# A change to a kernel

A Trainium2 kernel in Tile. Each change is traced through the code before it is run; then its result is given, and at the end why.

## The inputs

From the reference program:

~~~python
D_MODEL = 1024
BATCH = 1
SEQ = 256
DEPTH = 1
GLA_HEADS = 4
GLA_DK = D_MODEL // 2
GLA_DV = D_MODEL
GLA_DKH = GLA_DK // GLA_HEADS
GLA_DVH = GLA_DV // GLA_HEADS
GATE_RANK = 16
GATE_TAU = 16.0
CHUNK = 64
CONV_DIM = D_MODEL
CONV_WIDTH = 3
IN_SIZES = (GLA_DK, GLA_DK, GLA_DV, GATE_RANK, GLA_DV, CONV_DIM, CONV_DIM, CONV_DIM, D_MODEL, D_MODEL)
IN_COLS = sum(IN_SIZES)
IN_SPLITS = tuple(int(s) for s in np.cumsum(IN_SIZES)[:-1])
N_GROUPS = 8
EXPERTS_PER_GROUP = 8
N_EXPERTS = N_GROUPS * EXPERTS_PER_GROUP
TOP_K = 2
D_EXPERT = D_MODEL // 2
MOE_BLOCK = 256
EPS = 1e-6
kernel_name = "hybrid_gla_shortconv_hiermoe_adaln"
_drawn_inputs = setup_inputs
def setup_inputs(seed: int = 0) -> dict:
    key = jax.random.key(seed)
    ks = jax.random.split(key, 24)
    D, L = D_MODEL, DEPTH
    def nrm(k, shape, scale):
        return jax.random.normal(k, shape, jnp.float32) * scale
    return {
        "x": nrm(ks[0], (BATCH, SEQ, D), 1.0),
        "c": nrm(ks[1], (BATCH, D), 1.0),
        "mod_w": nrm(ks[2], (L, D, 6 * D), 0.5 * D ** -0.5),
        "mod_b": nrm(ks[3], (L, 6 * D), 0.02),
        "norm1_g": 1.0 + nrm(ks[4], (L, D), 0.02),
        "w_in": nrm(ks[5], (L, D, IN_COLS), D ** -0.5),
        "gate_w2": nrm(ks[6], (L, GATE_RANK, GLA_DK), GATE_RANK ** -0.5),
        "gate_b": nrm(ks[7], (L, GLA_DK), 0.1),
        "gla_norm_g": 1.0 + nrm(ks[8], (L, GLA_DV), 0.02),
        "conv_w": nrm(ks[9], (L, CONV_WIDTH, CONV_DIM), CONV_WIDTH ** -0.5),
        "w_gla_out": nrm(ks[10], (L, GLA_DV, D), GLA_DV ** -0.5),
        "w_conv_out": nrm(ks[11], (L, CONV_DIM, D), CONV_DIM ** -0.5),
        "w_out": nrm(ks[12], (L, D, D), D ** -0.5),
        "norm2_g": 1.0 + nrm(ks[13], (L, D), 0.02),
        "router_group_w": nrm(ks[14], (L, D, N_GROUPS), D ** -0.5),
        "router_group_b": nrm(ks[15], (L, N_GROUPS), 0.01),
        "router_expert_w": nrm(ks[16], (L, D, N_EXPERTS), D ** -0.5),
        "router_expert_b": nrm(ks[17], (L, N_EXPERTS), 0.01),
        "expert_w1": nrm(ks[18], (L, N_EXPERTS, D, D_EXPERT), D ** -0.5),
        "expert_w3": nrm(ks[19], (L, N_EXPERTS, D, D_EXPERT), D ** -0.5),
        "expert_w2": nrm(ks[20], (L, N_EXPERTS, D_EXPERT, D), D_EXPERT ** -0.5),
        "final_norm_g": 1.0 + nrm(ks[21], (D,), 0.02),
    }
def setup_inputs(seed=0):
    import zlib
    import numpy as np
    out = dict(_drawn_inputs(seed))
    spreads = {}
    factors = {'norm1_g': 5.977,
     'gate_w2': 3.72,
     'gate_b': 8.0,
     'gla_norm_g': 64.0,
     'norm2_g': 24.999,
     'router_group_b': 64.0,
     'router_expert_b': 64.0,
     'final_norm_g': 7.704}
    for name, (base, spread) in spreads.items():
        noise = np.random.default_rng([zlib.crc32(name.encode()), seed]).standard_normal(out[name].shape)
        drawn = base * np.exp(spread * noise) if base else spread * noise
        out[name] = __import__('jax').numpy.asarray(drawn.astype(out[name].dtype))
    for name, factor in factors.items():
        out[name] = (out[name] * factor).astype(out[name].dtype)
    return out
~~~

## The kernel

This version passes the check below. Parts that the changes do not touch are left out, as marked.

~~~python
from contextlib import ExitStack
import concourse.bass as bass
import concourse.tile as tile
from concourse import mybir
from concourse._compat import with_exitstack
F32 = mybir.dt.float32
F32R = mybir.dt.float32r
BF = mybir.dt.bfloat16
I32 = mybir.dt.int32
U32 = mybir.dt.uint32
AF = mybir.ActivationFunctionType
OP = mybir.AluOpType
AX = mybir.AxisListType
D = 1024
KT = 8
TOK = 256
TT = 2
H = 4
NE = 64
CAP = 32
EPG = 4
NGRP = NE // EPG
NU = 12
NOV = 15
EPS = 1e-6
CB, CN1, CN2, CGG, CCW, CGB, NCOL = 0, 48, 56, 64, 72, 96, 100
class Stream:
    def __init__(self, nc, pool, units):
        self.nc, self.pool, self.units = nc, pool, units
        self.tiles, self.tags, self.n, self.late = {}, {}, 0, {}
    def free(self, tag):
        if self.n == len(self.units):
            return
        key, pieces = self.units[self.n]
        self.n += 1
        if key[0] == "rest":
            self.rest(key[1:])
            return self.free(tag)
        t = self.pool.tile([128, 4096], F32, name="unit", tag=tag)
        self.tiles[key], self.tags[key] = t, tag
        for dst, src, late in pieces:
            if late:
                self.late.setdefault(key, []).append((dst, src))
            else:
                self.nc.sync.dma_start(dst(t), src)
    def rest(self, key):
        for dst, src in self.late.pop(key):
            self.nc.sync.dma_start(dst(self.tiles[key]), src)
    def done(self, key, keep=False):
        tag = self.tags.pop(key)
        del self.tiles[key]
        if not keep:
            self.free(tag)
        return tag
@with_exitstack
def trunk_kernel(ctx: ExitStack, tc: tile.TileContext, xT: bass.AP, c: bass.AP, modw: bass.AP,
# ... lines 57 to 59 left out
    V, S, T, G = nc.vector, nc.scalar, nc.tensor, nc.gpsimd
    sm = ctx.enter_context(tc.tile_pool(name="sm", bufs=1))
    big = ctx.enter_context(tc.tile_pool(name="big", bufs=1))
    pm = ctx.enter_context(tc.tile_pool(name="pm", bufs=1, space=bass.MemoryType.PSUM))
    pz_cm = tc.tile_pool(name="pz", bufs=1, space=bass.MemoryType.PSUM)
# ... lines 65 to 68 left out
    def mt(*shape):
        i = mring[rot["m"] % len(mring)]
        rot["m"] += 1
        return pm.tile([128, *(shape or (512,))], F32, name="m", tag=f"M{i}")
    def zt(*shape):
        i = rot["z"] % 4
        rot["z"] += 1
        return pz.tile([128, *(shape or (2, TOK))], F32, name="z", tag=f"Z{i}")
    def bcast_rows(ap, n):
        return bass.AP(tensor=ap.tensor, offset=ap.offset, ap=[[0, 128], [1, n]])
    def fl(t):
        return t.rearrange("p a b -> p (a b)")
    def whole(src):
        return [(lambda t: t, src, False)]
    def quarters(src, late=()):
        return [(lambda t, i=i: t[:, 1024 * i:1024 * i + 1024], src[:, 1024 * i:1024 * i + 1024], i in late)
                for i in range(4)]
    worder = ["v0", "v1", "q", "k", "r0", "r1", "c0", "c1", "h0", "h1", "b0", "b1",
              "a0", "a1", "g0", "g1", "A0", "A1", "C0", "C1", "O0", "O1"]
    wpos = {n: i for i, n in enumerate(worder)}
    LATE = {"k": 4, "r1": 5, "c1": 6, "h1": 7, "b1": 8, "a0": 9, "a1": 10, "g0": 11}
    units = [(("m", i), quarters(modw[i])) for i in range(2)]
    units += [(("w", "v0"), quarters(win[0])), (("w", "q"), quarters(win[2], late=(2, 3)))]
    units += [(("m", i), quarters(modw[i])) for i in (2, 3)]
    units += [(("w", "v1"), quarters(win[1])), (("rest", "w", "q"), None)]
    for n in worder[3:]:
        units.append((("w", n), whole(win[wpos[n]])))
        if n in LATE:
            units.append((("m", LATE[n]), whole(modw[LATE[n]])))
    last = NGRP - 1
    for g in range(NGRP):
        for u in range(NU):
            if g < last or u < KT:
                units.append((("e", g, u), whole(ew[g, u])))
                continue
            hh, fp = (u - KT) // 2, (u - KT) % 2
            pieces = []
            for i in range(2):
# ... lines 107 to 112 left out
    def unit(*u):
        return st.tiles[u].rearrange("p (b k) -> p b k", b=4)
    xt = big.tile([128, 4, 1024], F32, name="xt", tag="T5")
# ... lines 116 to 121 left out
    colt = sm.tile([128, NCOL], F32, name="colt")
    S.dma_start(colt, cols)
    e11 = big.tile([128, 4096], F32, name="e11", tag="T11")
# ... lines 125 to 131 left out
    gt2 = sm.tile([128, 1024], F32, name="gt")
# ... lines 133 to 136 left out
    G.iota(jp, pattern=[[1, 128]], base=0, channel_multiplier=-1)
    onesf = sm.tile([128, 128], F32, name="onesf")
    V.memset(onesf, 1.0)
    epsc = sm.tile([128, 1], F32, name="epsc")
    V.memset(epsc, EPS)
    onec = onesf[:, 0:1]
    ident = sm.tile([128, 128], F32, name="ident")
    V.tensor_scalar(ident, jp, 0.0, None, op0=OP.is_equal)
    cmask = sm.tile([128, 128], I32, name="cmask")
    V.tensor_scalar(cmask, jp, 0.0, None, op0=OP.is_ge)
    V.memset(cmask[0:64, 64:128], 0)
    tri = sm.tile([128, 128], BF, name="tri")
    V.tensor_scalar(tri, jp, 0.0, None, op0=OP.is_gt)
    onesb = sm.tile([128, 128], BF, name="onesb")
    V.memset(onesb, 1.0)
    io = sm.tile([128, 128], F32, name="io")
    G.iota(io, pattern=[[1, 128]], base=0, channel_multiplier=0, allow_small_or_imprecise_dtypes=True)
    iog = sm.tile([128, NGRP + 4], F32, name="iog")
    G.iota(iog, pattern=[[128, NGRP + 4]], base=0, channel_multiplier=0,
           allow_small_or_imprecise_dtypes=True)
    G.memset(smask, 1.0)
    G.memset(smask.rearrange("p (c t) -> p c t", t=64)[:, :, 0:1], 0.0)
    modc = sm.tile([128, 48], F32, name="modc")
    dum = sm.tile([128, 1], F32, name="dum")
    S.activation(cB, cB, AF.Silu)
    S.activation(dum, epsc, AF.Sqrt)
    def mod_blk(i, b):
        V.scalar_tensor_tensor(scr, unit("m", i)[:, b], 1.0, cB, op0=OP.mult, op1=OP.mult,
                               accum_out=modc[:, 4 * i + b:4 * i + b + 1])
    def mod_done(i):
        s = slice(4 * i, 4 * i + 4)
        V.tensor_add(modc[:, s], modc[:, s], colt[:, CB + 4 * i:CB + 4 * i + 4])
        st.done(("m", i))
    def mod_unit(i):
        for b in range(4):
            mod_blk(i, b)
        mod_done(i)
    tmp = big.tile([128, 2, KT, TOK], F32, name="tmp", tag="T8")
    xnt, hf = tmp[:, 0], tmp[:, 1]
    A1 = sm.tile([128, KT], F32, name="A1")
    hhl = big.tile([128, 2, KT, TOK], F32R, name="hhl", tag="T4")
    hl = (hhl[:, 0], hhl[:, 1])
    def xnorm(i):
        s = slice(4 * i, 4 * i + 4)
        V.tensor_mul(xnt[:, s], xres[:, s], rstd1[:, None, :].to_broadcast([128, 4, TOK]))
    def h_a1(i):
        V.scalar_tensor_tensor(A1[:, 4 * i:4 * i + 4], modc[:, 8 * i:8 * i + 4], 1.0,
                               colt[:, CN1 + 4 * i:CN1 + 4 * i + 4], op0=OP.add, op1=OP.mult)
    def h_hi(k):
        cb = 8 * (k // 4) + 4 + k % 4
        V.tensor_scalar(hf[:, k], xnt[:, k], A1[:, k:k + 1], modc[:, cb:cb + 1], op0=OP.mult, op1=OP.add)
        S.copy(hl[0][:, k], hf[:, k])
    def h_lo(k):
        V.tensor_sub(hl[1][:, k], hf[:, k], hl[0][:, k].bitcast(F32))
# ... lines 191 to 193 left out
    ps = mt(2, 256)
    for tt in range(TT):
        for k in range(KT):
            T.matmul(ps[:, tt, 0:1], xnt[:, k, 128 * tt:128 * tt + 128], onec, start=(k == 0), stop=(k == KT - 1))
    rc = sm.tile([128, TT], F32, name="rc")
# ... lines 199 to 204 left out
    for tt in range(TT):
# ... lines 206 to 217 left out
    P = {}
    for b, (kind, n, i) in enumerate(items):
        P.setdefault(n if kind[0] not in "vq" else kind, b)
    sp = {}
    def split_h(b):
        if b >= len(items):
            return
        kind, n, i = items[b]
        if b % 2 == 0:
            sp[b // 2] = big.tile([128, 2, 2, 1024], F32R, name="sp", tag=f"T{6 + b // 2 % 2}")
        S.copy(sp[b // 2][:, b % 2, 0], unit("w", n)[:, i])
    def split_l(b):
        if b >= len(items):
            return
        kind, n, i = items[b]
        t = sp[b // 2][:, b % 2]
        V.tensor_sub(t[:, 1], unit("w", n)[:, i], t[:, 0].bitcast(F32))
        if i == 3:
            st.done(("w", n))
    PASSES = ((0, 0), (0, 1), (1, 0))
    def mm_blk(b, ps, rhs):
        t = sp[b // 2][:, b % 2].rearrange("p s (k m) -> p s k m", k=KT)
        n = 0
        for k in range(KT):
            for ws, rs in PASSES:
                T.matmul(ps, t[:, ws, k], rhs[rs][:, k], start=(n == 0), stop=(n == 23))
                n += 1
    def mm_q(b, kind, i, pq):
        t = sp[b // 2][:, b % 2].rearrange("p s (j k m) -> p s j k m", j=2, k=4)
        for j in range(2):
            for k in range(4):
                for n, (ws, rs) in enumerate(PASSES):
                    T.matmul(pq[i % 2][:, j], t[:, ws, j, k], hl[rs][:, k + 4 * (i // 2)],
                             start=(kind == "qA" and j == 0 and k == 0 and n == 0),
                             stop=(kind == "qB" and j == 1 and k == 3 and n == 2), skip_group_check=True)
    def mm_v(b, kk, pv):
        t = sp[b // 2][:, b % 2]
        for tt in range(TT):
            for n, (ws, rs) in enumerate(PASSES):
                for hh in range(2):
                    T.matmul(pv[tt][hh], hl[rs][:, kk, 128 * tt:128 * tt + 128],
                             t[:, ws, 512 * hh:512 * hh + 512],
                             start=(kk == 0 and n == 0), stop=(kk == 7 and n == 2))
# ... lines 261 to 274 left out
    def mod_h2():
        for b in range(2, 4):
            mod_blk(2, b)
        mod_done(2)
        h_a1(1)
        mod_unit(3)
        for k in range(4, 8):
            h_hi(k)
        for k in range(4, 8):
            h_lo(k)
    ga = big.tile([128, 4, H, TOK], F32, name="ga", tag="T9")
    gb = big.tile([128, 4, H, TOK], F32, name="gb", tag="T10")
    la, bb, eb, enb = (ga[:, i] for i in range(4))
    ekb, qt, kt_, ks = (gb[:, i] for i in range(4))
    rso = ekb
    decay = sm.tile([128, H, 4], F32, name="decay")
    b4 = bb.rearrange("p h (c t) -> p (h c) t", t=64)
    def gate0():
        ps = mt()
        for k in range(KT):
            j = k % 4
            T.matmul(ps[32 * j:32 * j + 32, :TOK], wgt[:, k], hf[:, k], start=(k < 4), stop=(k >= 4))
        S.copy(gdt, ps[:, :TOK])
    def gate1(i):
        ps = mt(2, TOK)
        for j in range(2):
            h = 2 * i + j
            T.matmul(ps[:, j], gw2t[:, 128 * h:128 * h + 128], gdt, start=True, stop=True)
        for j in range(2):
            h = 2 * i + j
            S.activation(la[:, h], ps[:, j], AF.Identity, bias=colt[:, CGB + h:CGB + h + 1])
    def gate2():
        S.activation(bb, la, AF.Abs)
        S.activation(bb, bb, AF.Exp, scale=-1.0)
    def gate3():
        S.activation(bb, bb, AF.Ln, bias=onec)
    def gate4():
        V.scalar_tensor_tensor(la, la, 0.0, bb, op0=OP.min, op1=OP.subtract)
        V.tensor_tensor_scan(fl(bb), smask, fl(la), 0.0, op0=OP.mult, op1=OP.add)
    def gate5():
        S.activation(eb, bb, AF.Exp, scale=1.0 / 16)
    def gate6():
        V.tensor_sub(ekb.rearrange("p h (c t) -> p (h c) t", t=64),
                     b4[:, :, 63:64].to_broadcast([128, 16, 64]), b4)
        S.activation(enb, bb, AF.Exp, scale=-1.0 / 16)
    def gate7():
        V.tensor_copy(decay, eb.rearrange("p h (c t) -> p h c t", t=64)[:, :, :, 63])
        S.activation(ekb, ekb, AF.Exp, scale=1.0 / 16)
    L = {}
    def gla_setup():
        g2 = big.tile([128, 4, 1024], F32, name="gc", tag="T11")
        L["kst"] = g2[:, 0].rearrange("p (t d) -> p t d", t=2)
        L["at"] = g2[:, 1].rearrange("p (t h i) -> p t h i", t=2, h=H)
        for ch, i in ((1, 2), (2, 3), (3, 0)):
            L["S", ch] = g2[:, i].rearrange("p (h d) -> p h d", h=H)
        V.memset(g2[:, 1], 0.0)
    def gla_kst():
        L["pk"] = []
        for tt in range(TT):
            ps = mt(H, 128)
            for h in range(H):
                T.transpose(ps[:, h], ks[:, h, 128 * tt:128 * tt + 128], ident)
            L["pk"].append(ps)
    def gla_kst2():
        for tt in range(TT):
            S.copy(L["kst"][:, tt], fl(L["pk"][tt]))
    def gla_attn():
        L["pa"] = []
        for tt in range(TT):
            s = slice(128 * tt, 128 * tt + 128)
            ps = mt(H, 128)
            for h in range(H):
                T.matmul(ps[:, h], kt_[:, h, s], qt[:, h, s], start=True, stop=True)
            L["pa"].append(ps)
    def gla_attn2(tt):
        V.copy_predicated(L["at"][:, tt], cmask[:, None, :].to_broadcast([128, H, 128]), L["pa"][tt])
    def gla_state(ch):
        tt, r = ch // 2, slice(64 * (ch % 2), 64 * (ch % 2) + 64)
        L["ps"] = []
        for hp in range(2):
            ps = mt(2, 256)
            for j in range(2):
                h = 2 * hp + j
                T.matmul(ps[:, j], L["kst"][r, tt, 128 * h:128 * h + 128],
                         L["v"][r, tt, 256 * h:256 * h + 256], start=True, stop=True)
            L["ps"].append(ps)
    def gla_state2(ch):
        new = L["S", ch + 1]
        for h in range(H):
            if ch == 0:
                S.copy(new[:, h], L["ps"][h // 2][:, h % 2])
            else:
                V.scalar_tensor_tensor(new[:, h], L["S", ch][:, h], decay[:, h, ch:ch + 1],
                                       L["ps"][h // 2][:, h % 2], op0=OP.mult, op1=OP.add)
    def gla_o(h):
        ps = mt(2, TOK)
        vt = L["v"]
        for a in range(2):
            f = 256 * h + 128 * a
            for tt in range(TT):
                s = slice(128 * tt, 128 * tt + 128)
                T.matmul(ps[:, a, s], vt[:, tt, f:f + 128], L["at"][:, tt, h],
                         start=(a == 0 and tt == 0), stop=False, skip_group_check=True)
            for ch in range(1, 4):
                s = slice(64 * ch, 64 * ch + 64)
                T.matmul(ps[:, a, s], L["S", ch][:, h, 128 * a:128 * a + 128], qt[:, h, s],
                         start=False, stop=(a == 1 and ch == 3), skip_group_check=True)
        L["po", h] = ps
    def gla_o2(h):
        S.copy(L["o"][:, 2 * h:2 * h + 2], L["po", h])
        S.activation(L["osq"][:, 2 * h:2 * h + 2], L["po", h], AF.Square)
    def gla_ss(hp):
        ps = mt(2, TOK)
        for j in range(2):
            for a in range(2):
                T.matmul(ps[:, j], onesf, L["osq"][:, 4 * hp + 2 * j + a], start=(a == 0), stop=(a == 1))
        L["pr", hp] = ps
    def gla_ss2(hp):
        S.activation(rso[:, 2 * hp:2 * hp + 2], L["pr", hp], AF.Sqrt, bias=epsc, scale=1.0 / 256)
    def gla_ss3(hp):
        V.reciprocal(rso[:, 2 * hp:2 * hp + 2], rso[:, 2 * hp:2 * hp + 2])
    def o_norm(h):
        oT = L["o"]
        o = oT[:, 2 * h:2 * h + 2]
        V.tensor_mul(o, o, rso[:, h:h + 1].to_broadcast([128, 2, TOK]))
        for k in (2 * h, 2 * h + 1):
            V.scalar_tensor_tensor(oT[:, k], oT[:, k], colt[:, CGG + k:CGG + k + 1], L["sr"][:, k],
                                   op0=OP.mult, op1=OP.mult)
    def put_h(dst, x, s):
        S.copy(dst[:, 0, s], x)
    def put_l(dst, x, s):
        V.tensor_sub(dst[:, 1, s], x, dst[:, 0, s].bitcast(F32))
    def o_split(h, f):
        if f is put_h and h == 0:
            L["ohl"] = big.tile([128, 2, KT, TOK], F32R, name="ohl", tag="T10")
        f(L["ohl"], L["o"][:, 2 * h:2 * h + 2], slice(2 * h, 2 * h + 2))
    def conv_tap0(s):
        for k in range(s.start, s.stop):
            S.activation(L["cu"][:, 1, k], L["cu"][:, 0, k], AF.Identity, scale=colt[:, CCW + 16 + k:CCW + 17 + k])
    def conv_taps(s):
        for k in range(s.start, s.stop):
            u, t = L["cu"][:, 0, k], L["cu"][:, 1, k]
            for j in (1, 0):
                d = 2 - j
                V.scalar_tensor_tensor(t[:, d:], u[:, :TOK - d], colt[:, CCW + 8 * j + k:CCW + 8 * j + k + 1],
                                       t[:, d:], op0=OP.mult, op1=OP.add)
    todo = {}
    def at(i, f, *a):
        todo.setdefault(i, []).append((f, a))
    at(1, mod_blk, 2, 0)
    at(1, mod_blk, 2, 1)
    at(2, mod_h2)
    at(6, gate0)
# ... lines 428 to 433 left out
    at(12, gate6)
    at(13, gate7)
    r = P["r0"]
    at(r + 1, gla_setup)
    at(r + 1, gla_kst)
    at(r + 1, gla_attn)
    at(r + 2, gla_kst2)
    at(r + 2, gla_attn2, 0)
    at(r + 3, gla_attn2, 1)
    at(r + 3, gla_state, 0)
    at(r + 4, gla_state2, 0)
    at(r + 4, gla_state, 1)
    at(r + 5, gla_state2, 1)
    at(r + 5, gla_state, 2)
    at(r + 6, gla_state2, 2)
    at(r + 7, gla_o, 0)
    at(r + 7, gla_o, 1)
    at(r + 8, gla_o2, 0)
    at(r + 8, gla_o, 2)
    at(r + 8, gla_o, 3)
    at(r + 9, gla_o2, 1)
    at(r + 9, gla_o2, 2)
    at(r + 10, gla_o2, 3)
    at(r + 11, gla_ss, 0)
    at(r + 11, gla_ss, 1)
    at(r + 12, gla_ss2, 0)
    at(r + 12, gla_ss2, 1)
    at(r + 13, gla_ss3, 0)
    at(r + 13, gla_ss3, 1)
    for h in range(H):
        at(r + 14 + h, o_norm, h)
        at(r + 18 + 2 * h, o_split, h, put_h)
        at(r + 19 + 2 * h, o_split, h, put_l)
    mods = [14, 15, 16, 17, 22, 23, 24, 25, 30, 31, 32, 33, 38, 40, 42, 44, 46, *range(48, 63)]
    assert len(mods) == 32
    for n, b in enumerate(mods):
        at(b, mod_blk, 4 + n // 4, n % 4)
        if n % 4 == 3:
            at(b, mod_done, 4 + n // 4)
    A2 = sm.tile([128, KT], F32, name="A2")
    B2 = modc[:, 24:32]
    rconst = sm.tile([128, 72], F32, name="rconst")
    ssq = sm.tile([128, TT, 4], F32, name="ssq")
    r8 = xt[:, 2:4].rearrange("p a b -> p (a b)")
    def pre_router():
        V.scalar_tensor_tensor(A2, modc[:, 32:40], 1.0, colt[:, CN2:CN2 + 8], op0=OP.add, op1=OP.mult)
        ps = mt()
        for k in range(KT):
            T.matmul(ps[:, :72], B2[:, k:k + 1].to_broadcast([128, 128]), wrt[:, k],
                     start=(k == 0), stop=(k == KT - 1))
        V.tensor_add(rconst, ps[:, :72], rbt)
        V.tensor_mul(wrt, wrt, A2[:, :, None].to_broadcast([128, KT, 72]))
        S.activation(dum, epsc, AF.Sqrt)
    at(74, pre_router)
    def x1_stats(q):
        pt = mt(TT, 2, 128)
        for j in range(2):
            for tt in range(TT):
                s = slice(128 * tt, 128 * tt + 128)
                k = 2 * q + j
                T.matmul(L["pl"][:, tt, :72], xres[:, k, s], wrt[:, k], start=(k == 0 and tt == 0),
                         stop=(k == 7), skip_group_check=True)
                T.transpose(pt[:, tt, j], xres[:, k, s], ident)
        for tt in range(TT):
            S.activation(scr2, fl(pt[:, tt]), AF.Square, accum_out=ssq[:, tt, q:q + 1])
        acc4 = L["acc"].rearrange("p t (q d) -> p t q d", q=4)
        S.copy(acc4[:, :, q], pt.rearrange("p t j d -> p t (j d)"))
    scr2 = sm.tile([128, 256], F32, name="scr2")
    pv = [[zt(512) for _ in range(2)] for _ in range(TT)]
    pq = [pm.tile([128, 2, TOK], F32, name="m", tag=f"M{2 + i}") for i in range(2)]
    ps = None
    def evac(b, kind, n, i, ps):
        half = int(n[1:] or 0)
        q = 2 * half + i // 2
        s = slice(2 * q, 2 * q + 2)
        if kind == "vB" and i == 3:
            t = big.tile([128, 2, 2048], F32, name="vo", tag="T8")
            L["v"] = t[:, 0].rearrange("p (t d) -> p t d", t=2)
            L["o"] = t[:, 1].rearrange("p (k t) -> p k t", k=KT)
            for tt in range(TT):
                for hh in range(2):
                    S.copy(L["v"][:, tt, 512 * hh:512 * hh + 512], pv[tt][hh])
        elif kind == "qB" and i == 3:
            for j in range(2):
# ... lines 518 to 526 left out
        elif kind == "r":
            if q == 0:
                t = big.tile([128, 2, KT, TOK], F32, name="so", tag="T9")
                L["sr"], L["osq"] = t[:, 0], t[:, 1]
            S.activation(L["sr"][:, s], ps, AF.Silu)
        elif kind == "c":
            if q == 0:
                L["cu"] = big.tile([128, 2, KT, TOK], F32, name="cu", tag="T11")
# ... lines 535 to 539 left out
        elif kind == "b":
            if q == 0:
                L["chl"] = big.tile([128, 2, KT, TOK], F32R, name="chl", tag="T9")
# ... lines 543 to 548 left out
        elif kind in "ag":
            if kind == "a" and q == 0:
                L["sg"] = big.tile([128, 2, KT, TOK], F32, name="sg", tag="T8")
# ... lines 552 to 556 left out
        elif kind == "C":
            if q == 0:
                L["yhl"] = big.tile([128, 2, KT, TOK], F32R, name="yhl", tag="T4")
# ... lines 560 to 573 left out
    def o_setup():
        st.free("T9")
        wk = big.tile([128, 2, TT, D], F32, name="wk", tag="T8")
        L["acc"], L["h2"] = wk[:, 0], wk[:, 1]
        L["pl"] = mt(2, 128)
        mring.remove((rot["m"] - 1) % 4)
        rot["m"] = 0
    def run(b):
        for f, a in todo.pop(b, []):
            f(*a)
    pend = None
    nb = len(items)
    for b, (kind, n, i) in enumerate(items):
        if i % 2 == 0 and kind[0] not in "vq":
            ps = zt()
        split_h(b + 3)
        if pend:
            evac(b, *pend)
        split_l(b + 3)
        run(b)
        if kind[0] == "v":
            mm_v(b, 4 * (kind == "vB") + i, pv)
        elif kind[0] == "q":
            mm_q(b, kind, i, pq)
        else:
            rhs = {"A": "ohl", "C": "chl", "O": "yhl"}.get(kind)
            rhs = hl if rhs is None else (L[rhs][:, 0], L[rhs][:, 1])
            mm_blk(b, ps[:, i % 2], rhs)
        pend = (kind, n, i, ps)
    for t in ("T6", "T7", "T4"):
        st.free(t)
    run(nb)
    evac(nb, *pend)
    run(nb + 1)
    acc, h2 = L["acc"], L["h2"]
    assert not todo
    rs = sm.tile([128, 4], F32, name="rs")
    pl = L["pl"]
    V.tensor_reduce(rs[:, 2:4], ssq, axis=AX.X, op=OP.add)
    S.activation(rs[:, 0:2], rs[:, 2:4], AF.Sqrt, bias=epsc, scale=1.0 / D)
    V.reciprocal(rs[:, 0:2], rs[:, 0:2])
    o = [0]
    def scratch(*shape):
        n = 1
        for d in shape:
            n *= d
        t = r8[:, o[0]:o[0] + n]
        o[0] += n
        assert o[0] <= 2048
        if len(shape) == 2:
            t = t.rearrange("p (a b) -> p a b", a=shape[0])
        return t
    lg = scratch(2, 72)
    gm, gi = scratch(2, 8), scratch(2, 8).bitcast(U32)
    oh8, pr, el = scratch(2, 8), scratch(2, 64), scratch(2, 8)
    em, ei = scratch(2, 8), scratch(2, 8).bitcast(U32)
    gif, eid = scratch(2), scratch(2, 2)
    O1, O2 = scratch(2, 64), scratch(2, 64)
    big8 = scratch(2, 2)
    nm, ex, zz, pw = scratch(2, 2), scratch(2, 8), scratch(2, 2), scratch(2, 2)
    xb, incl, excl = scratch(64), scratch(64), scratch(64)
    ovs = scratch(2, 2)
    osum = sm.tile([128, 2, 64], BF, name="osum")
    rank = sm.tile([128, 2, 2], F32, name="rank")
    dst = sm.tile([128, 2, 2], F32, name="dst")
    dov = sm.tile([128, 2, 2], F32, name="dov")
    wt = sm.tile([128, 2, 2], F32, name="wt")
    dg = sm.tile([128, 4, NGRP], F32, name="dg")
    dgo = sm.tile([128, 4, 4], F32, name="dgo")
    ebi = sm.tile([128, 3, 16], I32, name="ebi")
    for tt in range(TT):
        V.scalar_tensor_tensor(lg[:, tt], pl[:, tt, :72], rs[:, tt:tt + 1], rconst, op0=OP.mult, op1=OP.add)
    for tt in range(TT):
        V.max(gm[:, tt], lg[:, tt, :8])
        V.max_index(gi[:, tt], gm[:, tt], lg[:, tt, :8])
    V.tensor_copy(gif, gi[:, :, 0])
    for tt in range(TT):
        S.activation(h2[:, tt], acc[:, tt], AF.Copy, scale=rs[:, tt:tt + 1])
    for tt in range(TT):
        V.tensor_scalar(oh8[:, tt], io[:, :8], gif[:, tt:tt + 1], None, op0=OP.is_equal)
    V.tensor_mul(pr.rearrange("p t (g e) -> p t g e", g=8), lg[:, :, 8:72].rearrange("p t (g e) -> p t g e", g=8),
                 oh8[:, :, :, None].to_broadcast([128, 2, 8, 8]))
    V.tensor_reduce(el, pr.rearrange("p t (g e) -> p t e g", g=8), axis=AX.X, op=OP.add)
    for tt in range(TT):
        V.max(em[:, tt], el[:, tt])
        V.max_index(ei[:, tt], em[:, tt], el[:, tt])
    V.tensor_copy(eid, ei[:, :, 0:2])
    V.scalar_tensor_tensor(eid, gif[:, :, None].to_broadcast([128, 2, 2]), 8.0, eid, op0=OP.mult, op1=OP.add)
    for k, ot in enumerate((O1, O2)):
        for tt in range(TT):
            V.tensor_scalar(ot[:, tt], io[:, :64], eid[:, tt, k:k + 1], None, op0=OP.is_equal)
    V.tensor_add(osum, O1, O2)
    pc = mt(4, 64)
    T.matmul(pc[:, 0], tri, osum[:, 0], start=True, stop=True)
    T.matmul(pc[:, 1], tri, osum[:, 1], start=True, stop=False)
    T.matmul(pc[:, 1], onesb, osum[:, 0], start=False, stop=True)
    T.matmul(pc[:, 2], onesb, osum[:, 0], start=True, stop=False)
    T.matmul(pc[:, 2], onesb, osum[:, 1], start=False, stop=True)
    for k, ot in enumerate((O1, O2)):
        for tt in range(TT):
            V.scalar_tensor_tensor(pr[:, tt], pc[:, tt], 1.0, ot[:, tt], op0=OP.mult, op1=OP.mult,
                                   accum_out=rank[:, tt, k:k + 1])
    V.tensor_scalar(big8, rank, float(CAP), 8192.0, op0=OP.is_ge, op1=OP.mult)
    V.scalar_tensor_tensor(dst, eid, float(CAP), rank, op0=OP.mult, op1=OP.add)
    V.tensor_add(dst, dst, big8)
    V.tensor_sub(dg, dst.rearrange("p t k -> p (t k)")[:, :, None].to_broadcast([128, 4, NGRP]),
                 iog[:, None, 0:NGRP].to_broadcast([128, 4, NGRP]))
    pz_cm.__exit__(None, None, None)
    pa = ctx.enter_context(tc.tile_pool(name="pa", bufs=2, space=bass.MemoryType.PSUM))
    mring[:] = [(mring[0] + i) % 4 for i in range(4)]
    rot["m"] = 0
    def weights():
        V.tensor_scalar(nm[:, :, 0], gm[:, :, 0], -1.0, None, op0=OP.mult)
        V.tensor_scalar(nm[:, :, 1], em[:, :, 0], -1.0, None, op0=OP.mult)
        for tt in range(TT):
            S.activation(ex[:, tt], lg[:, tt, :8], AF.Exp, bias=nm[:, tt, 0:1], accum_out=zz[:, tt, 0:1])
            S.activation(ex[:, tt], el[:, tt], AF.Exp, bias=nm[:, tt, 1:2], accum_out=zz[:, tt, 1:2])
            S.activation(pw[:, tt], em[:, tt, 0:2], AF.Exp, bias=nm[:, tt, 1:2])
        V.reciprocal(zz, zz)
        for tt in range(TT):
            V.tensor_scalar(pw[:, tt], pw[:, tt], zz[:, tt, 1:2], None, op0=OP.mult)
        V.tensor_add(rs[:, 2:4], pw[:, :, 0], pw[:, :, 1])
        V.reciprocal(rs[:, 2:4], rs[:, 2:4])
        for tt in range(TT):
            V.tensor_scalar(wt[:, tt], pw[:, tt], rs[:, 2 + tt:3 + tt], zz[:, tt, 0:1], op0=OP.mult, op1=OP.mult)
    def overflow_tables():
        V.tensor_scalar(xb, pc[:, 2], float(CAP), None, op0=OP.is_gt)
        for m in range(2, 8):
            V.scalar_tensor_tensor(xb, pc[:, 2], float(CAP * m), xb, op0=OP.is_gt, op1=OP.add)
        V.tensor_tensor_scan(incl, onesf[:, :64], xb, 0.0, op0=OP.mult, op1=OP.add)
        V.tensor_sub(excl, incl, xb)
        for k, ot in enumerate((O1, O2)):
            for tt in range(TT):
                V.scalar_tensor_tensor(pr[:, tt], excl, 1.0, ot[:, tt], op0=OP.mult, op1=OP.mult,
                                       accum_out=ovs[:, tt, k:k + 1])
        V.scalar_tensor_tensor(dov, ovs, float(CAP), rank, op0=OP.mult, op1=OP.add)
        V.tensor_scalar(big8, rank, float(CAP), 8192.0, op0=OP.is_lt, op1=OP.mult)
        V.scalar_tensor_tensor(dov, dov, -float(CAP), big8, op0=OP.add, op1=OP.add)
        V.tensor_sub(dgo, dov.rearrange("p t k -> p (t k)")[:, :, None].to_broadcast([128, 4, 4]),
                     iog[:, None, 0:4].to_broadcast([128, 4, 4]))
        cmp = gt2[:, 0:NOV * 64].rearrange("p (b e) -> p b e", b=NOV)
        V.tensor_tensor(cmp, incl[:, None, :].to_broadcast([128, NOV, 64]),
                        io[:, :NOV, None].to_broadcast([128, NOV, 64]), op=OP.is_le)
        V.memset(ebi, 0)
        ef = fl(pr)[:, 0:NOV]
        V.tensor_reduce(ef, cmp, axis=AX.X, op=OP.add)
        V.tensor_scalar(ebi[:, 0, :NOV], ef, float(NE - 1), None, op0=OP.min)
        V.tensor_scalar(ebi[:, 1, :NOV], ebi[:, 0, :NOV], 2, None, op0=OP.arith_shift_right)
        V.tensor_scalar(ebi[:, 2, :NOV], ebi[:, 0, :NOV], 3, None, op0=OP.bitwise_and)
        V.tensor_copy(ebi[:, 0, 15:16], incl[:, 63:64])
    P1 = sm.tile([128, 2, TT, 128], F32, name="P1")
    Pm = sm.tile([128, TT, 128], F32, name="Pm")
    gt, gT = gt2[:, 0:512], gt2[:, 512:1024].rearrange("p (f s) -> p f s", f=4)
    X = {}
    def slots(key, d, i):
        for k in range(2):
            for tt in range(TT):
                V.tensor_scalar(P1[:, k, tt], io, d[:, 2 * tt + k, i:i + 1], None, op0=OP.is_equal)
        V.tensor_add(Pm, P1[:, 0], P1[:, 1])
    def gather(key, i):
        xg = X["xg"][i % 2]
        for hh in range(2):
            ps = mt(4, 128)
            for k in range(4):
                for tt in range(TT):
                    f = 512 * hh + 128 * k
                    T.matmul(ps[:, k], h2[:, tt, f:f + 128], Pm[:, tt], start=(tt == 0), stop=(tt == 1))
            for k in range(4):
                kk = 4 * hh + k
                if k % 2 == 0:
                    S.activation(xg[:, kk], ps[:, k], AF.Identity, bias=B2[:, kk:kk + 1], scale=A2[:, kk:kk + 1])
                else:
                    V.tensor_scalar(xg[:, kk], ps[:, k], A2[:, kk:kk + 1], B2[:, kk:kk + 1],
                                    op0=OP.mult, op1=OP.add)
        X[key] = xg
    def slot_weights(key):
        for tt in range(TT):
            V.tensor_scalar(P1[:, 1, tt], P1[:, 1, tt], wt[:, tt, 1:2], None, op0=OP.mult)
            V.scalar_tensor_tensor(P1[:, 0, tt], P1[:, 0, tt], wt[:, tt, 0:1], P1[:, 1, tt],
                                   op0=OP.mult, op1=OP.add)
        ps = mt(TT, 128)
        for tt in range(TT):
            T.transpose(ps[:, tt], P1[:, 0, tt], ident)
        pwt = sm.tile([128, TT, 128], F32, name="pwt", bufs=2)
        S.copy(pwt, ps)
        X["w", key] = pwt
    def tile_mm(ps, lhsT, w, first, last):
        for hh in range(2):
            for j in range(EPG):
                T.matmul(ps[32 * j:32 * j + 32, 512 * hh:512 * hh + 512], lhsT[:, 32 * j:32 * j + 32],
                         w[:, j, 512 * hh:512 * hh + 512], start=first, stop=last)
    def l1_unit(ps, key, u, w):
        tile_mm(ps, X[key][:, u], w, u == 0, u == KT - 1)
    def act(ps):
        S.activation(gt, ps[:, 0:512], AF.Silu)
        V.tensor_mul(gt, gt, ps[:, 512:1024])
        p = mt(4, 128)
        for f in range(4):
            T.transpose(p[:, f], gt[:, 128 * f:128 * f + 128], ident)
        S.copy(gT, p)
    def l2_unit(ps, f, w):
        tile_mm(ps, gT[:, f], w, f == 0, f == 3)
    def evac_y(ps, hs=(0, 1)):
        s = slice(512 * hs[0], 512 * hs[-1] + 512)
        V.tensor_mul(X["y"][:, s], ps[:, s], X["g2r"][:, s])
    def combine(key, hs=(0, 1)):
        pwt = X["w", key]
        for hh in hs:
            for tt in range(TT):
                s = slice(512 * hh, 512 * hh + 512)
                ps = mt()
                T.matmul(ps, pwt[:, tt], X["y"][:, s], start=True, stop=True)
                V.tensor_add(acc[:, tt, s], acc[:, tt, s], ps)
    slots(0, dg, 0)
    X["xg"] = [xt[:, i].rearrange("p (k s) -> p k s", k=KT) for i in range(2)]
    X["y"], X["g2r"] = xt[:, 2], xt[:, 3]
    gather(0, 0)
    weights()
    slot_weights(0)
    overflow_tables()
    S.activation(dum, epsc, AF.Silu)
    for hh in range(2):
        p = mt(4, 128)
        for k in range(4):
            cc = 40 + 4 * hh + k
            T.transpose(p[:, k], modc[:, cc:cc + 1].to_broadcast([128, 128]), ident)
        S.copy(X["g2r"][:, 512 * hh:512 * hh + 512], fl(p))
    def overflow(tag):
        n = nc.values_load(ebi[0:1, 0, 15:16], min_val=0, max_val=NOV)
        rows = ew.rearrange("g u p (j d) -> (g u p) j d", j=EPG)
        with tc.If(n > 0):
            for og in range(4):
                with tc.If(n > 4 * og):
                    nb = min(4, NOV - 4 * og)
                    regs = []
                    for j in range(nb):
                        b = 4 * og + j
                        regs.append((nc.sync.value_load(ebi[0:1, 1, b:b + 1], min_val=0, max_val=NGRP - 1),
                                     nc.sync.value_load(ebi[0:1, 2, b:b + 1], min_val=0, max_val=EPG - 1)))
                    def load(u):
                        t = big.tile([128, EPG, 1024], F32, name="ov", tag=tag)
                        for j in range(EPG):
                            hi, lo = regs[min(j, nb - 1)]
                            nc.sync.dma_start(t[:, j:j + 1], rows[bass.ds(hi * (NU * 128) + u * 128, 128),
                                                                 bass.ds(lo, 1)])
                        return t
                    slots("o", dgo, og)
                    gather("o", 0)
                    slot_weights("o")
                    ps = pa.tile([128, D], F32, name="a")
                    for u in range(KT):
                        l1_unit(ps, "o", u, load(u))
                    act(ps)
                    ps = pa.tile([128, D], F32, name="a")
                    for f in range(4):
                        l2_unit(ps, f, load(KT + f))
                    evac_y(ps)
                    combine("o")
    OVG = NGRP - 3
    fgr = h2[:, 0]
    sq = h2[:, 1]
    for g in range(NGRP):
        if g == OVG:
            combine(g - 1)
            held = st.done(("e", g - 1, NU - 1), keep=True)
            overflow(held)
            slots(g, dg, g)
            gather(g, g)
            slot_weights(g)
            st.free(held)
        ps = pa.tile([128, D], F32, name="a")
        for u in range(KT):
            l1_unit(ps, g, u, unit("e", g, u))
            st.done(("e", g, u))
            if u == 2 and g > 0 and g != OVG:
                combine(g - 1)
            if u == 4 and g + 1 < NGRP and g + 1 != OVG:
                slots(g + 1, dg, g + 1)
                gather(g + 1, g + 1)
                slot_weights(g + 1)
        if g == last:
            S.dma_start(fgr, bcast_rows(fg, D))
        act(ps)
        ps = pa.tile([128, D], F32, name="a")
        if g < last:
            for f in range(4):
                l2_unit(ps, f, unit("e", g, KT + f))
                if not (g + 1 == OVG and f == 3):
                    st.done(("e", g, KT + f))
            evac_y(ps)
    S.activation(dum, epsc, AF.Sqrt)
    for hh in range(2):
# ... lines 866 to 878 left out
    for tt in range(TT):
# ... lines 880 to 885 left out
_INS = ["xT", "c", "modw", "cols", "win", "wgd", "gw2", "wr", "rb", "fg", "ew"]
def layouts(inp):
    import numpy as np
    a = {k: np.asarray(v) for k, v in inp.items()}
    def col(v):
        return v.reshape(-1, 128).T
    def fm(w):
        return w.reshape(KT, 128, 4, 128).transpose(1, 2, 0, 3).reshape(128, 4096)
    units = [(1, 0), (0, 0), (1, 1), (0, 1)] + [(ch, i) for ch in (2, 3, 4, 5) for i in range(2)]
    mw = a["mod_w"][0].reshape(D, 6, 2, 4, 128).transpose(1, 2, 4, 3, 0)
    mods = [mw[u].reshape(128, 4096) for u in units]
# ... lines 897 to 914 left out
    return {
# ... lines 916 to 919 left out
        "gw2": np.tile(np.pad(a["gate_w2"][0], ((0, 16), (0, 0))), (4, 1)),
# ... lines 921 to 924 left out
def kernel(**inputs):
# ... lines 926 to 930 left out
    for name, a in layouts(inputs).items():
        a = np.ascontiguousarray(a)
        arrays[f"in_{name}_dram"] = a
        args[name] = nc.dram_tensor(f"in_{name}_dram", a.shape, mybir.dt.from_np(a.dtype), kind="ExternalInput").ap()
    res = nc.dram_tensor("out_0_dram", (TOK, D), F32, kind="ExternalOutput").ap()
# ... lines 936 to 940 left out
~~~

## The check

Each version is built for the chip and then run in the instruction-level simulator with its race detector on. The run must end, and the outputs must be finite and agree with the reference within bounds. A version can fail by a data race, a semaphore race, a deadlock, NaN or inf, wrong values, a read of memory that it has not written, or a refusal by the build. The simulator fills memory that was never written with NaN and refuses most reads of bytes that still belong to an earlier tile. Tile gives a tile its slot at its first write; tiles of one tag take their slots in the order in which the code first writes them, while other ready work may be reordered; a deadlock over slots is found when the kernel is built. The race detector takes semaphore waits and drains, with what follows from them, as order. Queue order serves between TensorE's matmuls and transposes, except in the row-tile case below; on another engine it does not order a compute instruction's write after an earlier compute instruction's read, whatever the distance. It also counts as data races, when nothing orders them, two engines on one PSUM bank and 32-partition quadrant, reads included; two matmuls from different row tiles of one tiling mode into one bank and quadrant; and two Pool instructions in which different Q7 cores both read or both write the same 16 partitions, the cores being counted from each operand's start partition. A wait on an engine's compute instruction covers its earlier compute instructions. Most reads of SBUF or PSUM bytes last written under another tensor's name are refused, padding included.

## Change 1, to the kernel above

~~~diff
--- before.py
+++ after.py
@@ -86,7 +86,7 @@
     worder = ["v0", "v1", "q", "k", "r0", "r1", "c0", "c1", "h0", "h1", "b0", "b1",
               "a0", "a1", "g0", "g1", "A0", "A1", "C0", "C1", "O0", "O1"]
     wpos = {n: i for i, n in enumerate(worder)}
-    LATE = {"k": 4, "r1": 5, "c1": 6, "h1": 7, "b1": 8, "a0": 9, "a1": 10, "g0": 11}
+    LATE = {"k": 4, "r0": 5, "r1": 6, "c0": 7, "h0": 8, "b1": 9, "a1": 10, "g0": 11}
     units = [(("m", i), quarters(modw[i])) for i in range(2)]
     units += [(("w", "v0"), quarters(win[0])), (("w", "q"), quarters(win[2], late=(2, 3)))]
     units += [(("m", i), quarters(modw[i])) for i in (2, 3)]
@@ -156,6 +156,11 @@
            allow_small_or_imprecise_dtypes=True)
     G.memset(smask, 1.0)
     G.memset(smask.rearrange("p (c t) -> p c t", t=64)[:, :, 0:1], 0.0)
+    P1 = sm.tile([128, 2, TT, 128], F32, name="P1")
+    G.memset(P1, 0.0)
+    for h in range(H):
+        G.memset(P1[32 * h:32 * h + 1, h // 2, h % 2], 1.0)
+    scr2 = sm.tile([128, 256], F32, name="scr2")
     modc = sm.tile([128, 48], F32, name="modc")
     dum = sm.tile([128, 1], F32, name="dum")
     S.activation(cB, cB, AF.Silu)
@@ -235,13 +240,12 @@
         if i == 3:
             st.done(("w", n))
     PASSES = ((0, 0), (0, 1), (1, 0))
-    def mm_blk(b, ps, rhs):
+    def mm_blk(b, ps, rhs, k0=0, k1=KT, clear=True):
         t = sp[b // 2][:, b % 2].rearrange("p s (k m) -> p s k m", k=KT)
-        n = 0
-        for k in range(KT):
-            for ws, rs in PASSES:
-                T.matmul(ps, t[:, ws, k], rhs[rs][:, k], start=(n == 0), stop=(n == 23))
-                n += 1
+        for k in range(k0, k1):
+            for n, (ws, rs) in enumerate(PASSES):
+                T.matmul(ps, t[:, ws, k], rhs[rs][:, k], start=(clear and k == 0 and n == 0),
+                         stop=(k == KT - 1 and n == 2), skip_group_check=True)
     def mm_q(b, kind, i, pq):
         t = sp[b // 2][:, b % 2].rearrange("p s (j k m) -> p s j k m", j=2, k=4)
         for j in range(2):
@@ -286,7 +290,6 @@
     gb = big.tile([128, 4, H, TOK], F32, name="gb", tag="T10")
     la, bb, eb, enb = (ga[:, i] for i in range(4))
     ekb, qt, kt_, ks = (gb[:, i] for i in range(4))
-    rso = ekb
     decay = sm.tile([128, H, 4], F32, name="decay")
     b4 = bb.rearrange("p h (c t) -> p (h c) t", t=64)
     def gate0():
@@ -383,20 +386,27 @@
     def gla_o2(h):
         S.copy(L["o"][:, 2 * h:2 * h + 2], L["po", h])
         S.activation(L["osq"][:, 2 * h:2 * h + 2], L["po", h], AF.Square)
-    def gla_ss(hp):
-        ps = mt(2, TOK)
-        for j in range(2):
-            for a in range(2):
-                T.matmul(ps[:, j], onesf, L["osq"][:, 4 * hp + 2 * j + a], start=(a == 0), stop=(a == 1))
-        L["pr", hp] = ps
-    def gla_ss2(hp):
-        S.activation(rso[:, 2 * hp:2 * hp + 2], L["pr", hp], AF.Sqrt, bias=epsc, scale=1.0 / 256)
-    def gla_ss3(hp):
-        V.reciprocal(rso[:, 2 * hp:2 * hp + 2], rso[:, 2 * hp:2 * hp + 2])
+    def gla_ss():
+        ps = mt()
+        for a in range(2):
+            for h in range(H):
+                T.matmul(ps[32 * h:32 * h + 32, :TOK], onesf[:, :32], L["osq"][:, 2 * h + a],
+                         start=(a == 0), stop=(a == 1))
+        L["pr"] = ps
+    def gla_ss2():
+        S.activation(scr2, L["pr"][:, :TOK], AF.Sqrt, bias=epsc, scale=1.0 / 256)
+    def gla_ss3():
+        V.reciprocal(scr2, scr2)
+    def gla_ss4():
+        L["rso"] = []
+        for h in range(H):
+            if h % 2 == 0:
+                L["rso"].append(mt(2, TOK))
+            T.matmul(L["rso"][h // 2][:, h % 2], P1[:, h // 2, h % 2], scr2, start=True, stop=True)
     def o_norm(h):
         oT = L["o"]
         o = oT[:, 2 * h:2 * h + 2]
-        V.tensor_mul(o, o, rso[:, h:h + 1].to_broadcast([128, 2, TOK]))
+        V.tensor_mul(o, o, L["rso"][h // 2][:, h % 2:h % 2 + 1].to_broadcast([128, 2, TOK]))
         for k in (2 * h, 2 * h + 1):
             V.scalar_tensor_tensor(oT[:, k], oT[:, k], colt[:, CGG + k:CGG + k + 1], L["sr"][:, k],
                                    op0=OP.mult, op1=OP.mult)
@@ -421,6 +431,8 @@
     todo = {}
     def at(i, f, *a):
         todo.setdefault(i, []).append((f, a))
+    def pre(i, f, *a):
+        todo.setdefault((i, "pre"), []).append((f, a))
     at(1, mod_blk, 2, 0)
     at(1, mod_blk, 2, 1)
     at(2, mod_h2)
@@ -434,37 +446,35 @@
     at(12, gate6)
     at(13, gate7)
     r = P["r0"]
-    at(r + 1, gla_setup)
-    at(r + 1, gla_kst)
-    at(r + 1, gla_attn)
-    at(r + 2, gla_kst2)
-    at(r + 2, gla_attn2, 0)
-    at(r + 3, gla_attn2, 1)
-    at(r + 3, gla_state, 0)
-    at(r + 4, gla_state2, 0)
-    at(r + 4, gla_state, 1)
-    at(r + 5, gla_state2, 1)
-    at(r + 5, gla_state, 2)
-    at(r + 6, gla_state2, 2)
-    at(r + 7, gla_o, 0)
-    at(r + 7, gla_o, 1)
-    at(r + 8, gla_o2, 0)
-    at(r + 8, gla_o, 2)
-    at(r + 8, gla_o, 3)
+    pre(r + 1, gla_setup)
+    pre(r + 2, gla_kst)
+    pre(r + 2, gla_attn)
+    pre(r + 3, gla_kst2)
+    pre(r + 3, gla_attn2, 0)
+    pre(r + 4, gla_attn2, 1)
+    pre(r + 4, gla_state, 0)
+    pre(r + 5, gla_state2, 0)
+    pre(r + 5, gla_state, 1)
+    pre(r + 6, gla_state2, 1)
+    pre(r + 6, gla_state, 2)
+    pre(r + 7, gla_state2, 2)
+    pre(r + 8, gla_o, 0)
+    pre(r + 8, gla_o, 1)
+    pre(r + 9, gla_o2, 0)
+    pre(r + 9, gla_o, 2)
+    pre(r + 9, gla_o, 3)
     at(r + 9, gla_o2, 1)
-    at(r + 9, gla_o2, 2)
+    pre(r + 10, gla_o2, 2)
     at(r + 10, gla_o2, 3)
-    at(r + 11, gla_ss, 0)
-    at(r + 11, gla_ss, 1)
-    at(r + 12, gla_ss2, 0)
-    at(r + 12, gla_ss2, 1)
-    at(r + 13, gla_ss3, 0)
-    at(r + 13, gla_ss3, 1)
+    pre(r + 12, gla_ss)
+    pre(r + 13, gla_ss2)
+    pre(r + 14, gla_ss3)
+    pre(r + 15, gla_ss4)
     for h in range(H):
-        at(r + 14 + h, o_norm, h)
-        at(r + 18 + 2 * h, o_split, h, put_h)
-        at(r + 19 + 2 * h, o_split, h, put_l)
-    mods = [14, 15, 16, 17, 22, 23, 24, 25, 30, 31, 32, 33, 38, 40, 42, 44, 46, *range(48, 63)]
+        at(r + 16 + h, o_norm, h)
+        at(r + 20 + 2 * h, o_split, h, put_h)
+        at(r + 21 + 2 * h, o_split, h, put_l)
+    mods = [*range(13, 31), 41, 43, 45, 47, 48, 50, 51, 53, 54, 56, 57, 59, 60, 62]
     assert len(mods) == 32
     for n, b in enumerate(mods):
         at(b, mod_blk, 4 + n // 4, n % 4)
@@ -498,7 +508,6 @@
             S.activation(scr2, fl(pt[:, tt]), AF.Square, accum_out=ssq[:, tt, q:q + 1])
         acc4 = L["acc"].rearrange("p t (q d) -> p t q d", q=4)
         S.copy(acc4[:, :, q], pt.rearrange("p t j d -> p t (j d)"))
-    scr2 = sm.tile([128, 256], F32, name="scr2")
     pv = [[zt(512) for _ in range(2)] for _ in range(TT)]
     pq = [pm.tile([128, 2, TOK], F32, name="m", tag=f"M{2 + i}") for i in range(2)]
     ps = None
@@ -589,6 +598,7 @@
         split_h(b + 3)
         if pend:
             evac(b, *pend)
+        run((b, "pre"))
         split_l(b + 3)
         run(b)
         if kind[0] == "v":
@@ -598,7 +608,14 @@
         else:
             rhs = {"A": "ohl", "C": "chl", "O": "yhl"}.get(kind)
             rhs = hl if rhs is None else (L[rhs][:, 0], L[rhs][:, 1])
-            mm_blk(b, ps[:, i % 2], rhs)
+            if n == "O0" and i == 0:
+                mm_blk(b, ps[:, 0], rhs, 0, 6)
+                mm_blk(b + 1, ps[:, 1], rhs, 0, 6, clear=False)
+                mm_blk(b, ps[:, 0], rhs, 6, 8)
+            elif n == "O0" and i == 1:
+                mm_blk(b, ps[:, 1], rhs, 6, 8)
+            else:
+                mm_blk(b, ps[:, i % 2], rhs)
         pend = (kind, n, i, ps)
     for t in ("T6", "T7", "T4"):
         st.free(t)
@@ -625,10 +642,13 @@
         return t
     lg = scratch(2, 72)
     gm, gi = scratch(2, 8), scratch(2, 8).bitcast(U32)
-    oh8, pr, el = scratch(2, 8), scratch(2, 64), scratch(2, 8)
+    oh8, el = scratch(2, 8), scratch(2, 8)
     em, ei = scratch(2, 8), scratch(2, 8).bitcast(U32)
     gif, eid = scratch(2), scratch(2, 2)
-    O1, O2 = scratch(2, 64), scratch(2, 64)
+    OO = scratch(4, 64).rearrange("p (t k) e -> p t k e", t=2)
+    O1, O2 = OO[:, :, 0], OO[:, :, 1]
+    prr = scratch(4, 64).rearrange("p (t k) e -> p t k e", t=2)
+    pr = prr.rearrange("p t k e -> p (t k e)")[:, 0:128].rearrange("p (t e) -> p t e", t=2)
     big8 = scratch(2, 2)
     nm, ex, zz, pw = scratch(2, 2), scratch(2, 8), scratch(2, 2), scratch(2, 2)
     xb, incl, excl = scratch(64), scratch(64), scratch(64)
@@ -649,8 +669,8 @@
     V.tensor_copy(gif, gi[:, :, 0])
     for tt in range(TT):
         S.activation(h2[:, tt], acc[:, tt], AF.Copy, scale=rs[:, tt:tt + 1])
-    for tt in range(TT):
-        V.tensor_scalar(oh8[:, tt], io[:, :8], gif[:, tt:tt + 1], None, op0=OP.is_equal)
+    V.tensor_tensor(oh8, io[:, None, :8].to_broadcast([128, 2, 8]), gif[:, :, None].to_broadcast([128, 2, 8]),
+                    op=OP.is_equal)
     V.tensor_mul(pr.rearrange("p t (g e) -> p t g e", g=8), lg[:, :, 8:72].rearrange("p t (g e) -> p t g e", g=8),
                  oh8[:, :, :, None].to_broadcast([128, 2, 8, 8]))
     V.tensor_reduce(el, pr.rearrange("p t (g e) -> p t e g", g=8), axis=AX.X, op=OP.add)
@@ -659,22 +679,20 @@
         V.max_index(ei[:, tt], em[:, tt], el[:, tt])
     V.tensor_copy(eid, ei[:, :, 0:2])
     V.scalar_tensor_tensor(eid, gif[:, :, None].to_broadcast([128, 2, 2]), 8.0, eid, op0=OP.mult, op1=OP.add)
-    for k, ot in enumerate((O1, O2)):
-        for tt in range(TT):
-            V.tensor_scalar(ot[:, tt], io[:, :64], eid[:, tt, k:k + 1], None, op0=OP.is_equal)
+    V.tensor_tensor(OO, io[:, None, None, :64].to_broadcast([128, 2, 2, 64]),
+                    eid[:, :, :, None].to_broadcast([128, 2, 2, 64]), op=OP.is_equal)
     V.tensor_add(osum, O1, O2)
+    V.tensor_scalar(dst, eid, float(CAP), None, op0=OP.mult)
     pc = mt(4, 64)
     T.matmul(pc[:, 0], tri, osum[:, 0], start=True, stop=True)
     T.matmul(pc[:, 1], tri, osum[:, 1], start=True, stop=False)
     T.matmul(pc[:, 1], onesb, osum[:, 0], start=False, stop=True)
     T.matmul(pc[:, 2], onesb, osum[:, 0], start=True, stop=False)
     T.matmul(pc[:, 2], onesb, osum[:, 1], start=False, stop=True)
-    for k, ot in enumerate((O1, O2)):
-        for tt in range(TT):
-            V.scalar_tensor_tensor(pr[:, tt], pc[:, tt], 1.0, ot[:, tt], op0=OP.mult, op1=OP.mult,
-                                   accum_out=rank[:, tt, k:k + 1])
+    V.tensor_mul(prr, pc[:, 0:2, None, :].to_broadcast([128, 2, 2, 64]), OO)
+    V.tensor_reduce(rank, prr, axis=AX.X, op=OP.add)
     V.tensor_scalar(big8, rank, float(CAP), 8192.0, op0=OP.is_ge, op1=OP.mult)
-    V.scalar_tensor_tensor(dst, eid, float(CAP), rank, op0=OP.mult, op1=OP.add)
+    V.tensor_add(dst, dst, rank)
     V.tensor_add(dst, dst, big8)
     V.tensor_sub(dg, dst.rearrange("p t k -> p (t k)")[:, :, None].to_broadcast([128, 4, NGRP]),
                  iog[:, None, 0:NGRP].to_broadcast([128, 4, NGRP]))
@@ -721,7 +739,6 @@
         V.tensor_scalar(ebi[:, 1, :NOV], ebi[:, 0, :NOV], 2, None, op0=OP.arith_shift_right)
         V.tensor_scalar(ebi[:, 2, :NOV], ebi[:, 0, :NOV], 3, None, op0=OP.bitwise_and)
         V.tensor_copy(ebi[:, 0, 15:16], incl[:, 63:64])
-    P1 = sm.tile([128, 2, TT, 128], F32, name="P1")
     Pm = sm.tile([128, TT, 128], F32, name="Pm")
     gt, gT = gt2[:, 0:512], gt2[:, 512:1024].rearrange("p (f s) -> p f s", f=4)
     X = {}
@@ -788,16 +805,18 @@
     X["xg"] = [xt[:, i].rearrange("p (k s) -> p k s", k=KT) for i in range(2)]
     X["y"], X["g2r"] = xt[:, 2], xt[:, 3]
     gather(0, 0)
-    weights()
-    slot_weights(0)
-    overflow_tables()
-    S.activation(dum, epsc, AF.Silu)
-    for hh in range(2):
-        p = mt(4, 128)
-        for k in range(4):
-            cc = 40 + 4 * hh + k
-            T.transpose(p[:, k], modc[:, cc:cc + 1].to_broadcast([128, 128]), ident)
-        S.copy(X["g2r"][:, 512 * hh:512 * hh + 512], fl(p))
+    def after_start():
+        weights()
+        overflow_tables()
+        S.activation(dum, epsc, AF.Silu)
+    def after_start2():
+        slot_weights(0)
+        for hh in range(2):
+            p = mt(4, 128)
+            for k in range(4):
+                cc = 40 + 4 * hh + k
+                T.transpose(p[:, k], modc[:, cc:cc + 1].to_broadcast([128, 128]), ident)
+            S.copy(X["g2r"][:, 512 * hh:512 * hh + 512], fl(p))
     def overflow(tag):
         n = nc.values_load(ebi[0:1, 0, 15:16], min_val=0, max_val=NOV)
         rows = ew.rearrange("g u p (j d) -> (g u p) j d", j=EPG)
@@ -845,6 +864,10 @@
         for u in range(KT):
             l1_unit(ps, g, u, unit("e", g, u))
             st.done(("e", g, u))
+            if g == 0 and u == 0:
+                after_start()
+            if g == 0 and u == 3:
+                after_start2()
             if u == 2 and g > 0 and g != OVG:
                 combine(g - 1)
             if u == 4 and g + 1 < NGRP and g + 1 != OVG:
~~~

### Trace

1. Hunks in order.
 - `LATE`: new order of the mod units in the stream.
 - `P1` and `scr2` are made earlier. Pool zeroes `P1`, then sets one row of ones per head.
 - `mm_blk`: a k range and `clear`.
 - `rso` leaves T10. `gla_ss` uses one M tile with four column tiles, then `scr2`, then `gla_ss4` with two M tiles; `o_norm` reads PSUM.
 - `pre` hooks run between `evac` and `split_l`; `mods` is renumbered.
 - O0 blocks 0 and 1 are interleaved.
 - Scratch becomes `OO` and `prr`; `oh8`, the one-hots and `rank` become batched.
 - `weights`, `overflow_tables`, `slot_weights(0)` and the g2r build move into group 0.

2. Does every unit arrive before use? The item list is partly left out; four columns per unit in `worder` order, with v and q filling 0..11, gives k=12, r0=16, r1=20, and O0=80. The new stream is k, m4, r0, m5, r1, m6, c0, m7, c1, h0, m8, h1, b0, b1, m9, a0, a1, m10, g0, m11, g1. The initial tag list is left out; four stream slots are the tight case.
 - At b=8 the slots hold k, m4, r0, m5. k done at b=12 brings r1.
 - At b=16 r0 and m4 bring m6 and c0. At b=20 r1 and m5 bring m7 and c1. At b=24 c0 and m6 bring h0 and m8. At b=28 c1 and m7 bring h1 and b0.
 - At 32 b1 comes, at 36 m9, at 40 a0, at 43 (m8 done) a1, at 44 m10, at 48 g0, at 50 m11, at 52 g1.
 - Uses: m5 17..20, m6 21..24, m7 25..28, m8 29, 30, 41, 43, m9 45..50, m10 51..56, m11 57..62. `split_h` of h0 is at b=29, of a1 at 49, of g1 at 57.

 Each is loaded before its first read. `mods` has 18+14=32 entries, as the assert wants, and ends at 62, before `pre_router` at 74.

3. Who writes `P1` before `gla_ss4`? `G.memset(P1, 0.0)` fills all of it, and `P1[32 * h:32 * h + 1, h // 2, h % 2]` sets row 32h. Could the two Pool writes race? The second starts at partition 32, so by the check's count core 0 writes partitions that core 2 wrote in the first. The Trainium skill's GPSIMD page says consecutive Pool instructions are no barrier between cores and a semaphore wait is needed where one reads partitions that a different core wrote in the preceding one. No manual synchronization is used here: these are ordinary tile accesses outside a critical section, and Tile tracks write-after-write on one tile and generates its semaphores. Whether its same-engine wait is emitted is not printed code; the documented duty covers it. This remains the riskiest access.

4. Is the norm arithmetic right? `ps[32 * h:32 * h + 32, :TOK]` with `onesf[:, :32]` gives 32 equal rows of the head's sum over both `a`. The `start` at `a == 0` clears bits only in the written quadrant, so the head loop inside the `a` loop keeps four separate groups. Every one of 128 rows is written before `gla_ss2` reads. `scr2` is [128, 256], TOK columns. `P1[:, h // 2, h % 2]` then selects row 32h into all 128 outputs; the other products are zero times finite values. The second `start` in a bank clears bits, not the completed first half. `o_norm` has one PSUM input and one SBUF input, legal for VectorE.

5. Do the shifted hooks break a tag? With r=16, `gla_o` for heads 2 and 3 runs at pre(25) and reads S, `at` in T11 and `qt` in T10. The next T11 tile, `cu`, is written by evac of c's first pair, at b=26. `ohl` takes T10 at 36. `osq` is read at pre(28), `sr` at 32..35; `chl` takes T9 at b=43. `L["o"]` is last split at 43; `sg` takes T8 at 50. The left-out evac lines limit this to the printed pair slices, which imply evacuation after a pair.

 M tags: kst a,b; attn c,d; states a,b / c,d / a,b; outputs c,d then a,b; ss takes c after `gla_o2(0)`; rso takes d and a after `gla_o2(1)` and `(2)`. No later mt call is due before 74 in printed code. The cycle holds.

6. Does `mm_blk` without clear sum correctly? At O0 i=0, `ps[:, 0]` k=0 clears the whole 2 KiB bank. `ps[:, 1]` with `clear=False` finds clear bits, overwrites on k=0, then adds to k=5. Then `ps[:, 0]` adds k=6,7, and block 81 finishes `ps[:, 1]` with k=6,7. No second start comes between. The weights of b+1 were split at b-2, and sp[40] holds both blocks. The next tile on that tag is first written by `split_h(84)`, whose release also waits for block 81's reads, which do not depend on it: no cycle.

7. Routing. Scratch sums to about 1,000 of 2048 columns. `OO` is [t, k, e]; `eid` and `rank` are [t, k]. `pc[:, 0:2, None, :]` has three free dims and is the only PSUM input. The reduce over e gives the rank of each choice, exact small integers. `pr` aliases `prr`, but `el` is reduced before `prr` is written. `dst` is eid times CAP plus rank plus big8, as before.

8. The delayed tables. Could `gather(0, 0)` reuse the bank of `pc` before `overflow_tables` reads `pc[:, 2]`? One more mt call shifts the ring, so it may want that tag. The release of `pc` waits on the `xb` reads, which depend on `pc` alone, not on gather or `l1_unit`; ready work can be scheduled ahead, so no cycle arises. `wt` is written at u=0, `slot_weights(0)` reads `P1` at u=3, and `slots(1)` overwrites it at u=4. g2r overlays scratch in xt, but its copies follow the tables' reads and overlaps are tracked; `evac_y` comes later.

9. Weighing: the streams, tags, accumulation bits and indices close. What is left is the Pool pair on `P1`, closed by Tile's tracked write-after-write from `G.memset(P1, 0.0)` to the row memsets, with some doubt about that wait. The forecast is a pass.

Verdict before the run: it passes the check (chance of passing: 75 in 100).

### Result

The version deadlocked.

~~~text
DeadlockException: Deadlock detected!
Tile m_3029 (needed by I-3030, InstMatmult from kernel.py::757) is waiting for a slot of tag 'M1' of pool 'pm' (bufs=1); all of that tag's slots are held by m_2994.
Tile unit_3051 (needed by I-3052, InstDMACopy from kernel.py::45) is waiting for a slot of tag 'T0' of pool 'big' (bufs=1); all of that tag's slots are held by unit_2322.
If the tiles on a line above must be live at the same time, raise bufs= for their tag or give some of them another tag.
  line 959, in kernel: with tile.TileContext(nc) as tc:
~~~

## Trying a fix

`m_3029` is the second-half PSUM tile of `gather(0, 0)`: it wants M1, and `m_2994` is by the numbering `pc`. The T0 line follows: `unit_2322` awaits the first `l1_unit`, issued behind that gather. `gla_ss` plus `gla_ss4` make three `mt` calls instead of two, which likely moved `pl` and brought `pc` onto this tag. `pc[:, 2]` is still read by `xb` in `overflow_tables`, behind the gather's own VectorE evacuations, which wait for `m_3029`. Step 8 trusted reordering to lift those reads; the message shows it did not. A repair must finish every `pc` read before the gather. Copying the counts into `excl`, idle until the tables overwrite it, does so for any ring position, costs no scratch and keeps the tables delayed.

~~~diff
--- before.py
+++ after.py
@@ -697,4 +697,5 @@
     V.tensor_sub(dg, dst.rearrange("p t k -> p (t k)")[:, :, None].to_broadcast([128, 4, NGRP]),
                  iog[:, None, 0:NGRP].to_broadcast([128, 4, NGRP]))
+    V.tensor_copy(excl, pc[:, 2])
     pz_cm.__exit__(None, None, None)
     pa = ctx.enter_context(tc.tile_pool(name="pa", bufs=2, space=bass.MemoryType.PSUM))
@@ -716,7 +717,7 @@
             V.tensor_scalar(wt[:, tt], pw[:, tt], rs[:, 2 + tt:3 + tt], zz[:, tt, 0:1], op0=OP.mult, op1=OP.mult)
     def overflow_tables():
-        V.tensor_scalar(xb, pc[:, 2], float(CAP), None, op0=OP.is_gt)
+        V.tensor_scalar(xb, excl, float(CAP), None, op0=OP.is_gt)
         for m in range(2, 8):
-            V.scalar_tensor_tensor(xb, pc[:, 2], float(CAP * m), xb, op0=OP.is_gt, op1=OP.add)
+            V.scalar_tensor_tensor(xb, excl, float(CAP * m), xb, op0=OP.is_gt, op1=OP.add)
         V.tensor_tensor_scan(incl, onesf[:, :64], xb, 0.0, op0=OP.mult, op1=OP.add)
         V.tensor_sub(excl, incl, xb)
~~~

The last read of `pc` now precedes both tiles of `gather(0, 0)` in the code, so M1 can be released before `m_3029` is written, and the first `l1_unit` can then free T0. `excl` holds exact small counts until `V.tensor_sub(excl, incl, xb)` replaces them, after `xb` is complete, and the scratch total is unchanged. What weighs against it is a fault that the build's stop hid, above all the overlapping Pool memsets of `P1`. Chance of passing: 82 in 100.

The patched version passed the check.

The run confirms that ending the reads of `pc` before `gather(0, 0)` removes the deadlock; the patched version was not run on a chip. It does not show which condition kept the `xb` reads back: the order behind the VectorE evacuations is the try's reading. The patch cures the fault for the check and gives up only one added VectorE copy ahead of the gather. Computing `xb` there would be another place to mend. The try's "must finish every `pc` read before the gather" is stricter than the rule: a tag for `pc` that no tile of the gather wants would also break this wait.

## Why change 1 failed

The deciding rule, from the Tile rules, is that a slot is freed only after all accesses of its tile. The ring's start and some of its hooks are left out. The count here takes the ring as M0 to M3 with the first `gla_kst` tile on M0, `o_setup` after `pre_router`, then `x1_stats` four times, and no unseen `mt` call from `gla_kst` on. Before the change it puts `pc` on M2, while the first gather took M0 and M1. With one more call before `pl`, it moves `pl` from M1 to M2 and puts `pc` on M1, the tag that the message names. `slot_weights(0)` was then the first to want M2, and the build did bring the `xb` reads in without a block.

On a chip. The build stops while the instructions are being ordered, so no program exists and nothing reaches a chip.

The trace in hindsight. Step 8 went wrong. It asked the right question, saying one more mt call "shifts the ring", but left the tag uncounted and closed with "ready work can be scheduled ahead, so no cycle arises". It took permission to reorder for granted, while a left-out line, `tc.manual_schedule()`, has each engine issue its instructions in the order written. Step 9 repeats the error where it says that the tags close.

Two things changed together. The ring moved by one tile, and in the changed loop `st.done(("e", g, u))` stands before `after_start()`, with a T0 slot that depends on the blocked gather. In the passing kernel no unit load stood between `slot_weights(0)` and `overflow_tables()`. The runs do not separate the two.

Step 5 closed "The cycle holds" at item 74, short of `pl`, `pc` and the rebuilt `mring`. The Pool pair of step 3, ranked riskiest, is not what the message names, and the patched version keeps it and passes. Step 8 also misplaced g2r: by step 7's count the scratch ends within the first 1024 columns of `r8`, which are `xt[:, 2]`, so `X["y"]` overlays it and `X["g2r"]`, `xt[:, 3]`, does not. That slip has no part in the failure.

To carry over. When a change alters the number of rotating PSUM tiles or moves a tile's last read later, recount which tag each later tile takes. If a tile needed by earlier code wants that slot, do not close the case on the scheduler being free to move the read forward.
